# A change to a kernel

A Trainium2 kernel in Tile. Each change is traced through the code before it is run; then its result is given, and at the end why.

## The inputs

From the reference program:

~~~python
D_MODEL = 2048
BATCH = 1
SEQ = 256
DEPTH = 2
GRID_W = 64
CTX_LEN = 256
N_MIXERS = 3
HEAD_DIM = 128
N_HEADS = D_MODEL // HEAD_DIM
N_KV_HEADS = 4
GQA_GROUP = N_HEADS // N_KV_HEADS
Q_BLOCK = 128
ROPE_THETA = 10000.0
D_FF = -(-8 * D_MODEL // (3 * 256)) * 256
HYENA_EMB = 33
HYENA_ORDER = 64
HYENA_FAST_DECAY = 0.3
HYENA_SLOW_DECAY = 1.5
HYENA_TARGET = 1e-2
N_MOD = 6
NORM_EPS = 1e-6
F32 = jnp.float32
kernel_name = 'hybrid_hyena_shortconv_gqa_dit_trunk'
_drawn_inputs = setup_inputs
def setup_inputs(seed: int = 0) -> dict:
    key = jax.random.key(seed)
    n_a = len(range(0, DEPTH, N_MIXERS))
    n_b = len(range(1, DEPTH, N_MIXERS))
    n_c = len(range(2, DEPTH, N_MIXERS))
    keys = iter(jax.random.split(key, 40))
    def nrm(shape, scale):
        return jax.random.normal(next(keys), shape, F32) * scale
    d, f = D_MODEL, D_FF
    qkv_cols = (N_HEADS + 2 * N_KV_HEADS) * HEAD_DIM
    return {
        'x': nrm((BATCH, SEQ, d), 1.0),
        'c': nrm((BATCH, d), 1.0),
        'ctx': nrm((BATCH, CTX_LEN, d), 1.0),
        'c_ctx': nrm((d,), 1.0),
        'norm1_g': 1.0 + nrm((DEPTH, d), 0.02),
        'norm2_g': 1.0 + nrm((DEPTH, d), 0.02),
        'w_mod': nrm((DEPTH, d, N_MOD * d), 0.5 * d ** -0.5),
        'b_mod': nrm((DEPTH, N_MOD * d), 0.02),
        'ffn_w_gate': nrm((DEPTH, d, f), d ** -0.5),
        'ffn_w_up': nrm((DEPTH, d, f), d ** -0.5),
        'ffn_w_down': nrm((DEPTH, f, d), f ** -0.5),
        'hy_w_in': nrm((n_a, d, 3 * d), d ** -0.5),
        'hy_b_in': nrm((n_a, 3 * d), 0.02),
        'hy_short_w': nrm((n_a, 3, 3 * d), 3 ** -0.5),
        'hy_short_b': nrm((n_a, 3 * d), 0.02),
        'hy_f_w1': nrm((n_a, HYENA_EMB, HYENA_ORDER), HYENA_EMB ** -0.5),
        'hy_f_b1': nrm((n_a, HYENA_ORDER), 0.1),
        'hy_f_w2': nrm((n_a, HYENA_ORDER, HYENA_ORDER), HYENA_ORDER ** -0.5),
        'hy_f_b2': nrm((n_a, HYENA_ORDER), 0.1),
        'hy_f_w3': nrm((n_a, HYENA_ORDER, HYENA_ORDER), HYENA_ORDER ** -0.5),
        'hy_f_b3': nrm((n_a, HYENA_ORDER), 0.1),
        'hy_f_w4': nrm((n_a, HYENA_ORDER, 2 * d), 0.01),
        'hy_f_freq': 1.0 + nrm((n_a, HYENA_ORDER), 0.02),
        'hy_skip': nrm((n_a, d), 1.0),
        'hy_w_out': nrm((n_a, d, d), d ** -0.5),
        'hy_b_out': nrm((n_a, d), 0.02),
        'sc_w_in': nrm((n_b, d, 3 * d), d ** -0.5),
        'sc_conv_w': nrm((n_b, 3, d), 3 ** -0.5),
        'sc_w_out': nrm((n_b, d, d), d ** -0.5),
        'at_w_qkv': nrm((n_c, d, qkv_cols), d ** -0.5),
        'at_q_g': 1.0 + nrm((n_c, HEAD_DIM), 0.02),
        'at_k_g': 1.0 + nrm((n_c, HEAD_DIM), 0.02),
        'at_w_o': nrm((n_c, d, d), d ** -0.5),
        'final_g': 1.0 + nrm((d,), 0.02),
    }
def setup_inputs(seed=0):
    import zlib
    import numpy as np
    out = dict(_drawn_inputs(seed))
    spreads = {}
    factors = {'norm1_g': 2.882,
     'norm2_g': 6.739,
     'hy_b_in': 3.446,
     'hy_short_b': 3.93,
     'hy_f_b1': 3.921,
     'hy_f_b2': 3.534,
     'hy_f_b3': 2.883,
     'hy_f_freq': 8.0,
     'hy_b_out': 45.847,
     'final_g': 8.09}
    for name, (base, spread) in spreads.items():
        noise = np.random.default_rng([zlib.crc32(name.encode()), seed]).standard_normal(out[name].shape)
        drawn = base * np.exp(spread * noise) if base else spread * noise
        out[name] = jnp.asarray(drawn.astype(out[name].dtype))
    for name, factor in factors.items():
        out[name] = (out[name] * factor).astype(out[name].dtype)
    return out
~~~

## The kernel

This version passes the check below. Parts that the changes do not touch are left out, as marked.

~~~python
import math
from contextlib import ExitStack, nullcontext
import numpy as np
import concourse.bass as bass
import concourse.tile as tile
from concourse import mybir
from concourse.masks import make_identity
from concourse._compat import with_exitstack
F32 = mybir.dt.float32
F32R = mybir.dt.float32r
I32 = mybir.dt.int32
AF = mybir.ActivationFunctionType
ALU = mybir.AluOpType
P = 128
D = 2048
KT = D // P
T = 256
FF = 5632
NFA, NFB = 24, 20
G = 4
EPS = 1e-6
# ... lines 22 to 38 stand in the diff
PI2_1 = 6.28125
PI2_2 = 0.0019350051879882812
PI2_3 = 2.0 * math.pi - PI2_1 - PI2_2
_VEC = [
    ("n1g", 2 * KT), ("n2g", 2 * KT), ("bmod", 2 * 6 * KT), ("hbin", 3 * KT),
    ("hsw", 9 * KT), ("hsb", 3 * KT), ("hbo", KT), ("scw", 3 * KT), ("fg", KT),
]
NV = sum(n for _, n in _VEC)
VOFF = {}
_o = 0
for _n, _c in _VEC:
# ... lines 50 to 64 stand in the diff
    def urgent(n):
        return tc.high_priority(n) if n else nullcontext()
    def nm(s):
        uid[0] += 1
        return f"{s}_{uid[0]}"
    def S(shape, dt=F32, name="s"):
        return slot.tile(shape, dt, tag="slot", name=nm(name))
    def t1(name="t1", dt=F32):
        return tmp.tile([P, T], dt, tag="t1", name=nm(name))
    def t2(name="t2", dt=F32):
        return tmp.tile([P, 512], dt, tag="t2", name=nm(name), bufs=4)
# ... lines 76 to 99 stand in the diff
    ones = cst.tile([P, P], F32, name="ones")
    nc.vector.memset(ones, 1.0)
    ident = cst.tile([P, P], F32, name="ident")
# ... lines 103 to 110 stand in the diff
    NU = 4
    upad = []
    for i in range(NU):
        u = cst.tile([P, T + 2], F32, name=f"upad{i}")
        nc.gpsimd.memset(u, 0.0)
        upad.append(u)
    ucount = [0]
# ... lines 118 to 120 left out
    macc, mval, msc = {}, {}, {}
    for l in range(2):
        for m in range(6):
            macc[l, m] = cst.tile([P, KT, 2], F32, name=f"macc{l}_{m}")
            mval[l, m] = cst.tile([P, KT], F32, name=f"mval{l}_{m}")
# ... lines 126 to 135 left out
    for kb in range(4):
        for m in (1, 0):
            for kt in range(4 * kb, 4 * kb + 4):
                for h in range(2):
                    fin = (kt == 4 * kb + 3 and h == 1)
                    mod_list.append((0, m, kt, h, (4 * kb, 4 * kb + 4) if fin else None))
    for l, ms in ((0, (2,)), (0, (4, 3)), (0, (5,)), (1, (1, 0)), (1, (2,)), (1, (4, 3)), (1, (5,))):
        for kb in range(4):
# ... lines 144 to 148 left out
    def emit_mods(n):
        for _ in range(n):
            if mod_pos[0] >= len(mod_list):
                return
            l, m, kt, h, fin = mod_list[mod_pos[0]]
            mod_pos[0] += 1
            r = rawp.tile([P, 1024], F32, tag="raw", name=nm("mraw"))
            nc.sync.dma_start(out=r, in_=A["wm"][l, m, kt, h])
            nc.vector.scalar_tensor_tensor(
                out=r, in0=r, scalar=1.0, in1=cb[:, h * 1024:(h + 1) * 1024],
                op0=ALU.mult, op1=ALU.mult, accum_out=macc[l, m][:, kt, h:h + 1])
            if fin:
                mod_finish(l, m, *fin)
    def mods_through(n):
        emit_mods(max(0, n - mod_pos[0]))
    mod_end = {(e[0], e[1], e[2] // 4): i + 1 for i, e in enumerate(mod_list)}
    def need_mods(l, m, kb=3):
        mods_through(mod_end[l, m, kb])
    def split(dst_hi, dst_lo, src):
# ... lines 168 to 186 stand in the diff
        emit_mods(n)
    bg = []
    def flush_bg():
        while bg:
            bg.pop(0)()
    def next_chunk():
        i = spos[0]
        spos[0] += 1
        while semit[0] < min(i + LA + 1, len(stream)):
            emit_chunk(semit[0])
            semit[0] += 1
# ... lines 198 to 221 stand in the diff
        for _ in range(3):
# ... lines 223 to 229 stand in the diff
            for i, c in enumerate(cols):
                nc.tensor.matmul(p[:, h:h + 1], c, ones[:, 0:1], start=(i == 0), stop=(i == len(cols) - 1))
# ... lines 232 to 244 stand in the diff
        def fin(raw=False):
            q = ps("pr")
            nc.tensor.matmul(q[:, 0:T], ones, d, start=True, stop=True)
            if raw:
                return q[:, 0:T]
            r = cst.tile([P, T], F32, tag="rstd", name=nm("rstd"), bufs=1)
            nc.scalar.copy(out=r, in_=q[:, 0:T])
            return r
        return fin
    class Acc:
        def __init__(self):
            self.t = None
        def add(self, x4):
            sq = S([P, 4, T], F32, "sq")
            nc.scalar.activation(out=sq, in_=x4, func=AF.Square)
            h = t2("sqh").rearrange("p (a b) -> p a b", a=2)
            nc.vector.tensor_tensor(out=h, in0=sq[:, 0:2, :], in1=sq[:, 2:4, :], op=ALU.add)
            if self.t is None:
                self.t = S([P, 2, T], F32, "ssacc")
# ... lines 264 to 282 stand in the diff
            kt = 4 * kb + j
# ... lines 284 to 312 stand in the diff
    def load_filter(b):
        w4 = S([P, 512], F32, "w4")
        nc.sync.dma_start(out=w4, in_=A["w4"][b])
        sk = tmp.tile([1, 512], F32, tag="t2", name=nm("skip"), bufs=4)
        nc.sync.dma_start(out=sk, in_=A["hy_skip"][0:1, b * 512:(b + 1) * 512])
        w4t.append(w4)
        skt.append(sk)
    def sin_task(i):
        if i == 0:
            st0["h"] = sin_layer(fw1, zT, 0, L_ORD)
        elif i == 1:
            st0["h"] = sin_layer(fw2, st0["h"], 1, L_ORD)
# ... lines 325 to 331 stand in the diff
    x0 = []
    def load_x(kb):
# ... lines 334 to 352 stand in the diff
        nc.sync.dma_start(out=kdt["kd"], in_=A["k_kd"])
        kdt["dec"] = S([P, 2, 512], F32, "dec")
# ... lines 355 to 367 stand in the diff
        kt = S([P, 2, 512], F32, "Kspec")
        for j in range(2):
# ... lines 370 to 376 stand in the diff
        Kb[b].append(kt)
    def load_m():
        r = rawp.tile([P, 1024], F32, tag="raw", name=nm("draw"))
        nc.sync.dma_start(out=r, in_=A["k_m"])
        split(m_hi, m_lo, r)
    def a_task(kb):
        make_a(acts0, kb, x0[kb], st0["r"], 0, True)
    def seq(*steps):
        for s in steps:
            if isinstance(s, int):
# ... lines 387 to 398 stand in the diff
        a_task(kb)
    segs = []
# ... lines 401 to 407 stand in the diff
    def stage1(g):
        def run():
            pss = four_ps()
            lin(pss, a0, 0, KB1, True, True)
            pt = S([P, 4, T], F32, "part")
            for n in range(G):
                nc.scalar.activation(out=pt[:, n, :], in_=pss[n][:, 0:T], func=AF.Identity, bias=V("hbin", g * 4 + n))
            part[g] = pt
        return run
# ... lines 417 to 422 stand in the diff
        need_mods(0, 0, kb)
        a_task(kb)
    segs.insert(len(segs) - len(s1_groups) // 2 + 1, Seg(lambda: bg.append(lambda: late_act(2))))
    segs.append(Seg(lambda: late_act(3)))
    segs.append(Seg(load_m))
    def conv(u, out_ap, w, b_ap):
        c = t1("cv")
        if b_ap is None:
            nc.scalar.activation(out=c, in_=u[:, 1:T + 1], func=AF.Copy, scale=w(1))
# ... lines 432 to 438 left out
    x1c, x0c, vx, vT, Y, Z0 = {}, {}, {}, {}, {}, {}
    def stage2_part(g, dst, hooks={}):
        def run():
            pss = four_ps()
            lin(pss, a0, KB1, KT, True, True, hooks)
            pt = part.pop(g)
            o = S([P, 4, T], F32, "x1c")
            for n in range(G):
                u = next_upad()
                nc.vector.tensor_tensor(out=u[:, 1:T + 1], in0=pss[n][:, 0:T], in1=pt[:, n, :], op=ALU.add)
                hconv(u, o[:, n, :], g * 4 + n)
                if dst is vx:
                    nc.vector.tensor_tensor(out=o[:, n, :], in0=o[:, n, :], in1=x1c[g - 8][:, n, :], op=ALU.mult)
            dst[g % 4] = o
        return run
# ... lines 454 to 464 stand in the diff
    def seg_T(b):
        def run():
            h, l = S([P, 2, 512], F32R, "vTh"), S([P, 2, 512], F32R, "vTl")
            for t in range(2):
                pt = ps("pT")
                for n in range(G):
                    nc.tensor.transpose(out=pt[:, n * P:(n + 1) * P], in_=vx[b][:, n, t * P:(t + 1) * P], identity=ident)
                split(h[:, t, :], l[:, t, :], pt)
            vT[b] = (h, l)
        return run
    def seg_D(b):
        def run():
            h, l = vT.pop(b)
            U = []
            for f in range(4):
                pu = ps("pU")
                which, j = f // 2, f % 2
                for t in range(2):
                    c0 = which * 512 + t * 256 + j * P
                    wh, wl = m_hi[:, c0:c0 + P], m_lo[:, c0:c0 + P]
# ... lines 485 to 491 left out
            for j in range(2):
                for which in range(2):
                    a, c = t2("ym"), t2("yn")
                    k1, k2 = (Kc, Ks) if which == 0 else (Ks, Kc)
# ... lines 496 to 501 left out
    def seg_I(b):
        def run():
            yh, yl = Y.pop(b)
            z = S([P, 4, T], F32, "z")
            for n in range(G):
                pz = ps("pz")
                o = pz[:, 0:T]
                i = 0
                for which in range(2):
                    for j in range(2):
                        c0 = which * 512 + j * 256
                        mh, ml = m_hi[:, c0:c0 + 256], m_lo[:, c0:c0 + 256]
                        wh = yh[which][:, j, n * P:(n + 1) * P]
                        wl = yl[which][:, j, n * P:(n + 1) * P]
                        nc.tensor.matmul(o, wh, mh, start=(i == 0), stop=False)
                        nc.tensor.matmul(o, wh, ml, start=False, stop=False)
# ... lines 518 to 538 stand in the diff
            xt = S([P, 4, T], F32, "xres")
            nc.sync.dma_start(out=xt, in_=A["xT"][:, 4 * kb:4 * kb + 4, :])
            xres.append(xt)
    def bias_xres(ng):
        need_mods(0, 2, ng)
        gb = cst.tile([P, 4], F32, tag="gb", name=nm("gb"), bufs=2)
        nc.vector.tensor_tensor(out=gb, in0=mval[0, 2][:, 4 * ng:4 * ng + 4], in1=V("hbo", 4 * ng, 4), op=ALU.mult)
        for j in range(4):
            xa = xres[ng][:, j, :]
# ... lines 548 to 557 stand in the diff
            self.l, self.key = l, key
            self.sc, self.sh = (1, 0) if first else (4, 3)
            self.first = first
            self.h, self.lo = {}, {}
            self.done = 0
            self.pts = []
            entries[key] = self
        def prep(self, i):
            l, k0, n = self.l, 3 * i, min(3, KD - 3 * i)
            need_mods(l, self.sh, (k0 + n - 1) // 4)
            f = S([P, 3, XW], F32, "xs")[:, 0:n, :]
            for j in range(n):
                kt = k0 + j
                nc.scalar.activation(out=f[:, j, 0:T], in_=xres[kt // 4][:, kt % 4, :], func=AF.Copy,
                                     scale=msc[l, self.sc][:, kt:kt + 1])
            nc.vector.tensor_copy(out=f[:, :, T:XW],
                                  in_=mval[l, self.sh][:, k0:k0 + n].unsqueeze(2).to_broadcast([P, n, XW - T]))
            self.h[i], self.lo[i] = S([P, 3, XW], F32R, "xsh")[:, 0:n, :], S([P, 3, XW], F32R, "xsl")[:, 0:n, :]
            split(self.h[i], self.lo[i], f)
        def after(self, ng):
            while 3 * self.done < KD and PREP <= ng:
# ... lines 579 to 598 stand in the diff
            if i == 0:
                hooks = {HS: self.stats}
            else:
                hooks = {HR: self.stats2}
                for j, kb in enumerate(order[:3 - HR]):
                    hooks[HR + 1 + j] = lambda kb=kb: self.act(kb)
            lin(pss, self.rhs, 0, KD, True, True, hooks, XW)
# ... lines 606 to 608 left out
            pt = S([P, 4, T], F32, "pt")
# ... lines 610 to 618 left out
    def plain_part(rhs, k1):
        pss = four_ps()
        lin(pss, rhs, 0, k1, True, True)
        pt = S([P, 4, T], F32, "pt")
        for n in range(G):
            nc.scalar.copy(out=pt[:, n, :], in_=pss[n][:, 0:T])
        return pt, None
    def combine(o, acc, pc, n):
        pt, col = pc
        if col is None:
            nc.vector.tensor_tensor(out=o, in0=acc, in1=pt[:, n, :], op=ALU.add)
        else:
# ... lines 631 to 645 stand in the diff
            entries[key].after(ng)
        if key == "fin" and ng < 3:
            bg.append(lambda: final_scale(ng))
    def wout_seg(name, ng, ks, rhs, l, gate, key, nk, box, mods):
        k0, k1 = ks
# ... lines 651 to 664 stand in the diff
    segs.append(w0(0, (0, 12)))
    segs.append(Seg(seg_I(3)))
    segs.append(w0(0, (12, 16)))
    for ng in range(1, 4):
        segs.append(w0(ng, (0, 16)))
    def ffn(l, key_in, key_out, mods, mods0, nsplit):
        H, part2 = {}, {}
        en = Entry(l, False, key_in)
        def gu_part(g):
            def run():
                part2[g] = en.group(g, (0, 1) if nsplit > 2 else (2, 3, 0, 1)) if g < 2 else plain_part(en.get, KD)
            return Seg(run, [A["wgu"][l, g, c] for c in range(KD // 2)], mods0 if g > 1 else 0.0)
        def gu(g, k0):
            def run():
                if nsplit > 2 and g == 0:
# ... lines 680 to 700 stand in the diff
        f0 = 0
        for ph, nf in enumerate((NFA, NFB)):
# ... lines 703 to 717 stand in the diff
    ffn(0, "n2_0", "n1_1", MF0, MA, NSPLIT)
    e1 = Entry(1, True, "n1_1")
    gcS, cvS, Z1, psc = {}, {}, {}, {}
    def sc_part(i):
        def run():
            psc[i] = e1.group(i, (2, 3, 0, 1))
        return Seg(run, [A["sw_in"][(4, 8)[i], c] for c in range(KD // 2)], 0.0)
    segs.append(sc_part(0))
    segs.append(sc_part(1))
    def sc_seg(kind, b):
# ... lines 728 to 767 stand in the diff
    ffn(1, "n2_1", "fin", 0.2, 0.0, 2)
    def final_scale(kb):
        for j in range(4):
            xa = xres[kb][:, j, :]
# ... lines 772 to 778 stand in the diff
                nc.vector.tensor_tensor(out=o, in0=xres[kb][:, 2 * c:2 * c + 2, :],
                                        in1=r.unsqueeze(1).to_broadcast([P, 2, T]), op=ALU.mult)
# ... lines 781 to 788 stand in the diff
def _chunks(w):
    k, n = w.shape
    return np.ascontiguousarray(
        w.reshape(k // 256, 2, P, n // 512, 512).transpose(3, 0, 2, 1, 4)).reshape(n // 512, k // 256, P, 1024)
def _cols(v):
    return np.ascontiguousarray(v.reshape(-1, P).T)
def _shape_constants():
# ... lines 796 to 799 left out
    fb = np.linspace(1e-4, bands - 1, bands).astype(f32)[None, :]
# ... lines 801 to 807 left out
    dcol = np.exp(-t.astype(np.float64) * step * 512.0 * np.arange(4)[None, :]).astype(f32)
# ... lines 809 to 812 left out
    kd = np.concatenate([pack(np.cos(np.outer(lag, th))), pack(np.sin(np.outer(lag, th)))], axis=1)
# ... lines 814 to 821 left out
def kernel(**inputs):
# ... lines 823 to 825 left out
    arr = {
# ... lines 827 to 841 left out
        "wgu": np.stack([
            _chunks(np.stack([I["ffn_w_gate"][l].reshape(D, FF // 256, 256),
                              I["ffn_w_up"][l].reshape(D, FF // 256, 256)], axis=2).reshape(D, 2 * FF))
            for l in range(2)]),
        "wd": np.stack([_chunks(I["ffn_w_down"][l]) for l in range(2)]),
        "w4": np.ascontiguousarray(I["hy_f_w4"][0].reshape(L_ORD, 2, 4, 512).transpose(2, 1, 0, 3)).reshape(4, P, 512),
    }
    for k in ("hy_f_w1", "hy_f_w2", "hy_skip"):
        arr[k] = np.ascontiguousarray(I[k])
    arr.update(_shape_constants())
    nc = bacc.Bacc("TRN2", target_bir_lowering=False, num_devices=1)
# ... lines 853 to 859 stand in the diff
    return np.ascontiguousarray(got.transpose(2, 1, 0).reshape(1, T, D))
~~~

## The check

Each version is built for the chip and then run in the instruction-level simulator with its race detector on. The run must end, and the outputs must be finite and agree with the reference within bounds. A version can fail by a data race, a semaphore race, a deadlock, NaN or inf, wrong values, a read of memory that it has not written, or a refusal by the build. The simulator fills memory that was never written with NaN and refuses most reads of bytes that still belong to an earlier tile. Tile gives a tile its slot at its first write; tiles of one tag take their slots in the order in which the code first writes them, while other ready work may be reordered; a deadlock over slots is found when the kernel is built.

## Change 1, to the kernel above

~~~diff
--- before.py
+++ after.py
@@ -22,17 +22,17 @@
 L_EMB = 33
 L_ORD = 64
 KB1 = 8
+NLO = 4
 KD = 8
 NSPLIT = 10
-HM = 0.6
-HMO = 0.8
+HM = 0.5
+HMO = 1.0
 PREP = 2
-MF0, MA, ML1 = 0.57, 0.9, 0.66
+NX0 = 0
+MF0, MA, ML1 = 0.58, 0.9, 0.6
 HP = 0
 HS, HR = 2, 1
 HT, HD, HI = 1, 1, 4
-NAT = 0
-NATZ = 0
 XW = T + 2
 RSQRT_MAGIC = float(0x5F3759DF)
 ROUND_MAGIC = 12582912.0
@@ -50,15 +50,15 @@
     VOFF[_n] = _o
     _o += _c
 class Seg:
-    def __init__(self, fn, chunks=(), mods=0.0, native=0):
-        self.fn, self.chunks, self.mods, self.native = fn, list(chunks), mods, native
+    def __init__(self, fn, chunks=(), mods=0.0):
+        self.fn, self.chunks, self.mods = fn, list(chunks), mods
 @with_exitstack
 def trunk_kernel(ctx: ExitStack, tc: tile.TileContext, A, out):
     nc = tc.nc
     cst = ctx.enter_context(tc.tile_pool(name="cst", bufs=1))
     rawp = ctx.enter_context(tc.tile_pool(name="rawp", bufs=7))
-    hilo = ctx.enter_context(tc.tile_pool(name="hilo", bufs=3))
-    slot = ctx.enter_context(tc.tile_pool(name="slot", bufs=29))
+    hilo = ctx.enter_context(tc.tile_pool(name="hilo", bufs=4))
+    slot = ctx.enter_context(tc.tile_pool(name="slot", bufs=28))
     tmp = ctx.enter_context(tc.tile_pool(name="tmp", bufs=6))
     psp = ctx.enter_context(tc.tile_pool(name="psp", bufs=8, space=bass.MemoryType.PSUM))
     uid = [0]
@@ -76,24 +76,28 @@
     def ps(name="ps"):
         return psp.tile([P, 512], F32, tag="ps", name=nm(name))
     crow = []
-    for i in range(2):
-        r = S([1, 1024], F32, "crow")
-        nc.sync.dma_start(out=r, in_=A["c"][:, i * 1024:(i + 1) * 1024])
-        crow.append(r)
-    zT = cst.tile([L_EMB, T], F32, name="zT")
+    def load_c():
+        for i in range(2):
+            r = S([1, 1024], F32, "crow")
+            nc.sync.dma_start(out=r, in_=A["c"][:, i * 1024:(i + 1) * 1024])
+            crow.append(r)
+    fpar, fhid = S([P, 1024], F32, "fpar"), S([P, 1024], F32, "fhid")
+    zT = fpar[0:L_EMB, 0:T]
+    fw1 = fpar[0:L_EMB, 256:256 + L_ORD]
+    fw2 = fpar[0:L_ORD, 384:384 + L_ORD]
+    fw3 = fpar[0:L_ORD, 512:512 + P]
+    fcol = cst.tile([P, 4], F32, name="fcol")
     nc.sync.dma_start(out=zT, in_=A["k_zT"])
-    fw1 = cst.tile([L_EMB, L_ORD], F32, name="fw1")
     nc.sync.dma_start(out=fw1, in_=A["hy_f_w1"][0])
-    fcol = cst.tile([P, 4], F32, name="fcol")
     nc.sync.dma_start(out=fcol, in_=A["f_cols"])
-    fw2 = cst.tile([L_ORD, L_ORD], F32, name="fw2")
+    load_c()
     nc.sync.dma_start(out=fw2, in_=A["hy_f_w2"][0])
-    fw3 = cst.tile([L_ORD, P], F32, name="fw3")
     nc.sync.dma_start(out=fw3, in_=A["f_w3x2"])
     vec = cst.tile([P, NV], F32, name="vec")
-    nc.sync.dma_start(out=vec, in_=A["vecs"])
     dcol = cst.tile([P, 2, 4], F32, name="dcol")
-    nc.sync.dma_start(out=dcol, in_=A["k_dcol"])
+    def load_cols():
+        nc.sync.dma_start(out=dcol, in_=A["k_dcol"])
+        nc.sync.dma_start(out=vec, in_=A["vecs"])
     def V(name, i=0, n=1):
         o = VOFF[name] + i
         return vec[:, o:o + n]
@@ -103,8 +107,10 @@
     make_identity(nc, ident)
     epsc = cst.tile([P, 1], F32, name="epsc")
     nc.vector.memset(epsc, EPS)
+    fb = cst.tile([P, 3], F32, name="fb")
+    nc.vector.tensor_scalar(out=fb, in0=fcol[:, 0:3], scalar1=fcol[:, 3:4], scalar2=None, op0=ALU.mult)
     cb = cst.tile([P, D], F32, name="cb")
-    for i in range(4):
+    def c_task(i):
         pc = ps("pc")
         nc.tensor.matmul(pc, ones[0:1, :], crow[i // 2][:, (i % 2) * 512:(i % 2 + 1) * 512], start=True, stop=True)
         nc.scalar.activation(out=cb[:, i * 512:(i + 1) * 512], in_=pc, func=AF.Silu)
@@ -168,19 +174,16 @@
         nc.scalar.copy(out=dst_hi, in_=src)
         nc.vector.tensor_tensor(out=dst_lo, in0=src, in1=dst_hi.bitcast(F32), op=ALU.subtract)
     stream, spos, semit, ready = [], [0], [0], {}
-    LA = 2
+    LA = 3
     credit = [0.0]
     def emit_chunk(i):
-        ap, mods, native = stream[i]
+        ap, mods = stream[i]
         r = rawp.tile([P, 1024], F32, tag="raw", name=nm("wraw"))
         nc.sync.dma_start(out=r, in_=ap)
-        if native:
-            ready[i] = (r, None)
-        else:
-            hi = hilo.tile([P, 1024], F32R, tag="hi", name=nm("whi"))
-            lo = hilo.tile([P, 1024], F32R, tag="lo", name=nm("wlo"))
-            split(hi, lo, r)
-            ready[i] = (hi, lo)
+        hi = hilo.tile([P, 1024], F32R, tag="hi", name=nm("whi"))
+        lo = hilo.tile([P, 1024], F32R, tag="lo", name=nm("wlo"), bufs=NLO)
+        split(hi, lo, r)
+        ready[i] = (hi, lo)
         credit[0] += mods
         n = int(credit[0])
         credit[0] -= n
@@ -198,24 +201,24 @@
         if bg:
             bg.pop(0)()
         return ready.pop(i)
-    def lin(pss, rhs, k0, k1, start, stop, hooks={}, w=T):
+    def lin(pss, rhs, k0, k1, start, stop, hooks={}, w=T, wide=False):
         for kc in range(k0, k1, 2):
             hi, lo = next_chunk()
             if (kc - k0) // 2 in hooks:
                 hooks[(kc - k0) // 2]()
             for kk in range(2):
-                xh, xl = rhs(kc + kk)
+                xh, xl, both = rhs(kc + kk)
                 for n in range(G):
                     o = pss[n][:, 0:w]
                     c0 = kk * 512 + n * P
                     st = start and kc == k0 and kk == 0
                     sp = stop and kc + 2 >= k1 and kk == 1
-                    if lo is None:
-                        nc.tensor.matmul(o, hi[:, c0:c0 + P], xh, start=st, stop=sp)
-                        continue
                     wh, wl = hi[:, c0:c0 + P], lo[:, c0:c0 + P]
-                    nc.tensor.matmul(o, wh, xh, start=st, stop=False)
-                    nc.tensor.matmul(o, wh, xl, start=False, stop=False)
+                    if wide:
+                        nc.tensor.matmul(pss[n], wh, both, start=st, stop=False)
+                    else:
+                        nc.tensor.matmul(o, wh, xh, start=st, stop=False)
+                        nc.tensor.matmul(o, wh, xl, start=False, stop=False)
                     nc.tensor.matmul(o, wl, xh, start=False, stop=sp)
     def rsqrt_steps(v, y, a, b):
         nc.vector.tensor_scalar(out=y.bitcast(I32), in0=v.bitcast(I32), scalar1=-0.5, scalar2=RSQRT_MAGIC, op0=ALU.mult, op1=ALU.add)
@@ -223,7 +226,15 @@
             nc.vector.tensor_tensor(out=a, in0=y, in1=y, op=ALU.mult)
             nc.vector.scalar_tensor_tensor(out=b, in0=a, scalar=-0.5, in1=v, op0=ALU.mult, op1=ALU.mult)
             nc.vector.scalar_tensor_tensor(out=y, in0=b, scalar=1.5, in1=y, op0=ALU.add, op1=ALU.mult)
-    def rstd_from(parts):
+    def rsqrt_pool(v, y, a, b):
+        g = nc.gpsimd
+        g.tensor_scalar(out=y.bitcast(I32), in0=v.bitcast(I32), scalar1=-0.5, scalar2=RSQRT_MAGIC, op0=ALU.mult, op1=ALU.add)
+        for _ in range(3):
+            g.tensor_tensor(out=a, in0=y, in1=y, op=ALU.mult)
+            g.tensor_tensor(out=b, in0=a, in1=v, op=ALU.mult)
+            g.tensor_scalar(out=a, in0=b, scalar1=-0.5, scalar2=1.5, op0=ALU.mult, op1=ALU.add)
+            g.tensor_tensor(out=y, in0=y, in1=a, op=ALU.mult)
+    def rstd_from(parts, tail):
         p = ps("pss")
         for h in range(2):
             cols = [t[:, j, h * P:(h + 1) * P] for t in parts for j in range(t.shape[1])]
@@ -232,13 +243,7 @@
         rs = cst.tile([P, 4, 2], F32, tag="rs", name=nm("rs"), bufs=2)
         v, y, a, b = rs[:, 0, :], rs[:, 1, :], rs[:, 2, :], rs[:, 3, :]
         nc.scalar.activation(out=v, in_=p[:, 0:2], func=AF.Identity, scale=1.0 / D, bias=epsc)
-        g = nc.gpsimd
-        g.tensor_scalar(out=y.bitcast(I32), in0=v.bitcast(I32), scalar1=-0.5, scalar2=RSQRT_MAGIC, op0=ALU.mult, op1=ALU.add)
-        for _ in range(3):
-            g.tensor_tensor(out=a, in0=y, in1=y, op=ALU.mult)
-            g.tensor_tensor(out=b, in0=a, in1=v, op=ALU.mult)
-            g.tensor_scalar(out=a, in0=b, scalar1=-0.5, scalar2=1.5, op0=ALU.mult, op1=ALU.add)
-            g.tensor_tensor(out=y, in0=y, in1=a, op=ALU.mult)
+        (rsqrt_steps if tail else rsqrt_pool)(v, y, a, b)
         d = t1("rdiag")
         for h in range(2):
             nc.scalar.activation(out=d[:, h * P:(h + 1) * P], in_=ident, func=AF.Copy, scale=y[:, h:h + 1])
@@ -264,19 +269,20 @@
                 nc.vector.tensor_copy(out=self.t, in_=h)
             else:
                 nc.vector.tensor_tensor(out=self.t, in0=self.t, in1=h, op=ALU.add)
-        def rstd(self):
-            return rstd_from([self.t])
-    def act_tiles(nat=0):
-        n = (KT - nat + 3) // 4
-        hs = [S([P, 4, T], F32R, "ah") for _ in range(n)]
-        ls = [S([P, 4, T], F32R, "al") for _ in range(n)]
-        full = {}
-        if nat:
-            t = S([P, 4, T], F32, "af")
-            full = {KT - nat + i: t[:, i, :] for i in range(nat)}
-        return hs, ls, full
-    def getter(hs, ls, full):
-        return lambda k: (full[k], None) if k in full else (hs[k // 4][:, k % 4, :], ls[k // 4][:, k % 4, :])
+        def rstd(self, tail=False):
+            return rstd_from([self.t], tail)
+    def pairs(n, name):
+        ts = [S([P, 2, 2, T], F32R, name) for _ in range(n // 2)]
+        def get(k):
+            t = ts[k // 2]
+            return t[:, k % 2, 0, :], t[:, k % 2, 1, :], t[:, k % 2, :, :].rearrange("p a b -> p (a b)")
+        get.ts = ts
+        return get
+    def fold(p, o):
+        b = t1("fb")
+        nc.scalar.copy(out=b, in_=p[:, T:2 * T])
+        nc.vector.tensor_tensor(out=o, in0=p[:, 0:T], in1=b, op=ALU.add)
+        return o
     def make_a(acts, kb, xt, rstd, l, first):
         sc, sh = (1, 0) if first else (4, 3)
         for j in range(4):
@@ -284,29 +290,26 @@
             u = t1("an")
             nc.vector.scalar_tensor_tensor(out=u, in0=xt[:, j, :], scalar=msc[l, sc][:, kt:kt + 1], in1=rstd,
                                            op0=ALU.mult, op1=ALU.mult)
-            if kt in acts[2]:
-                nc.scalar.activation(out=acts[2][kt], in_=u, func=AF.Identity, bias=mval[l, sh][:, kt:kt + 1])
-                continue
-            hi = acts[0][kb][:, j, :]
+            hi, lo, _ = acts(kt)
             nc.scalar.activation(out=hi, in_=u, func=AF.Identity, bias=mval[l, sh][:, kt:kt + 1])
-            nc.vector.scalar_tensor_tensor(out=acts[1][kb][:, j, :], in0=u, scalar=mval[l, sh][:, kt:kt + 1],
+            nc.vector.scalar_tensor_tensor(out=lo, in0=u, scalar=mval[l, sh][:, kt:kt + 1],
                                            in1=hi.bitcast(F32), op0=ALU.add, op1=ALU.subtract)
     def sin_layer(w, rhs, bcol, n):
         p = ps("pf")
         nc.tensor.matmul(p[:n, :T], w, rhs, start=True, stop=True)
         y = tmp.tile([n, T], F32, tag="t1", name=nm("fy"))
-        nc.vector.tensor_scalar(out=y, in0=p[:n, :T], scalar1=fcol[:n, bcol:bcol + 1], scalar2=fcol[:n, 3:4],
-                                op0=ALU.add, op1=ALU.mult)
+        g = nc.vector
+        g.tensor_scalar(out=y, in0=p[:n, :T], scalar1=fcol[:n, 3:4], scalar2=fb[:n, bcol:bcol + 1], op0=ALU.mult, op1=ALU.add)
         k = tmp.tile([n, T], F32, tag="t1", name=nm("fk"))
-        nc.vector.tensor_scalar(out=k, in0=y, scalar1=1.0 / (2 * math.pi), scalar2=ROUND_MAGIC, op0=ALU.mult, op1=ALU.add)
-        nc.vector.tensor_scalar(out=k, in0=k, scalar1=-ROUND_MAGIC, scalar2=None, op0=ALU.add)
+        g.tensor_scalar(out=k, in0=y, scalar1=1.0 / (2 * math.pi), scalar2=ROUND_MAGIC, op0=ALU.mult, op1=ALU.add)
+        g.tensor_scalar(out=k, in0=k, scalar1=-ROUND_MAGIC, scalar2=None, op0=ALU.add)
         for c in (PI2_1, PI2_2, PI2_3):
-            nc.vector.scalar_tensor_tensor(out=y, in0=k, scalar=-c, in1=y, op0=ALU.mult, op1=ALU.add)
-        nc.vector.tensor_scalar(out=y, in0=y, scalar1=3.1415925, scalar2=-3.1415925, op0=ALU.min, op1=ALU.max)
-        h = cst.tile([n, T], F32, tag=f"fh{n}", name=nm("fh"), bufs=1)
+            g.scalar_tensor_tensor(out=y, in0=k, scalar=-c, in1=y, op0=ALU.mult, op1=ALU.add)
+        g.tensor_scalar(out=y, in0=y, scalar1=3.1415925, scalar2=-3.1415925, op0=ALU.min, op1=ALU.max)
+        h = fhid[0:n, bcol * T:(bcol + 1) * T]
         nc.scalar.activation(out=h, in_=y, func=AF.Sin)
         return h
-    acts0 = act_tiles(NAT)
+    acts0 = pairs(KT, "ax")
     m_hi, m_lo = S([P, 1024], F32R, "mh"), S([P, 1024], F32R, "ml")
     Kb, w4t, skt = [], [], []
     st0 = {}
@@ -325,7 +328,7 @@
         else:
             h = sin_layer(fw3, st0["h"], 2, P)
             nc.gpsimd.memset(h[L_ORD:P, 0:1], 0.0)
-            hn = cst.tile([P, T], F32, name="hneg")
+            hn = fhid[:, 3 * T:4 * T]
             nc.scalar.copy(out=hn[0:L_ORD, :], in_=h[0:L_ORD, :])
             nc.scalar.activation(out=hn[L_ORD:P, :], in_=h[L_ORD:P, :], func=AF.Copy, scale=-1.0)
             st0["hs"] = (h, hn)
@@ -334,19 +337,19 @@
         xt = S([P, 4, T], F32, "xin")
         nc.sync.dma_start(out=xt, in_=A["xT"][:, 4 * kb:4 * kb + 4, :])
         x0.append(xt)
+    sq0 = []
     def sq_task(kb):
-        if kb == 0:
-            st0["pss"] = ps("pss0")
         sq = S([P, 4, T], F32, "sq0")
         nc.scalar.activation(out=sq, in_=x0[kb], func=AF.Square)
-        for j in range(4):
-            nc.tensor.matmul(st0["pss"][:, 0:T], ones, sq[:, j, :], start=(kb == 0 and j == 0), stop=(kb == 3 and j == 3))
+        sq0.append(sq)
+        if kb:
+            nc.gpsimd.tensor_tensor(out=sq0[0], in0=sq0[0], in1=sq, op=ALU.add)
     def rstd_task():
-        v = S([P, T], F32, "rv")
-        y = cst.tile([P, T], F32, tag="rstd", name=nm("rstd"), bufs=1)
-        nc.vector.tensor_scalar(out=v, in0=st0["pss"][:, 0:T], scalar1=1.0 / D, scalar2=EPS, op0=ALU.mult, op1=ALU.add)
-        rsqrt_steps(v, y, S([P, T], F32, "ra"), S([P, T], F32, "rb"))
-        st0["r"] = y
+        h = t2("sqh").rearrange("p (a b) -> p a b", a=2)
+        nc.vector.tensor_tensor(out=h, in0=sq0[0][:, 0:2, :], in1=sq0[0][:, 2:4, :], op=ALU.add)
+        st0["fin"] = rstd_from([h], False)
+    def rfin_task():
+        st0["r"] = st0["fin"]()
     kdt = {}
     def load_k():
         kdt["kd"] = S([P, 1024], F32, "kd")
@@ -355,13 +358,13 @@
         nc.sync.dma_start(out=kdt["dec"], in_=A["k_decay"])
     def kfil_task(b, t):
         if t == 0:
-            st0["k"] = [S([P, 2, 512], F32, "kfil") for _ in range(2)]
+            st0["k", b] = [S([P, 2, 512], F32, "kfil") for _ in range(2)]
         for which in range(2):
             p = ps("pkf")
             nc.tensor.matmul(p, st0["hs"][which][:, t * P:(t + 1) * P], w4t[b], start=True, stop=True)
-            c = st0["k"][which][:, t, :]
-            nc.vector.scalar_tensor_tensor(out=c, in0=p, scalar=dcol[:, t, b:b + 1], in1=kdt["dec"][:, t, :],
-                                           op0=ALU.mult, op1=ALU.mult)
+            c = st0["k", b][which][:, t, :]
+            nc.scalar.activation(out=c, in_=p, func=AF.Copy, scale=dcol[:, t, b:b + 1])
+            (nc.gpsimd if which else nc.vector).tensor_tensor(out=c, in0=c, in1=kdt["dec"][:, t, :], op=ALU.mult)
             if which == 0 and t == 0:
                 nc.gpsimd.tensor_tensor(out=c[0:1, :], in0=c[0:1, :], in1=skt[b], op=ALU.add)
     def kspec_task(b, which):
@@ -370,7 +373,7 @@
             pk = ps("pk")
             for t in range(2):
                 c0 = which * 512 + t * 256 + j * P
-                nc.tensor.matmul(pk, kdt["kd"][:, c0:c0 + P], st0["k"][which][:, t, :], start=(t == 0), stop=(t == 1))
+                nc.tensor.matmul(pk, kdt["kd"][:, c0:c0 + P], st0["k", b][which][:, t, :], start=(t == 0), stop=(t == 1))
             nc.scalar.activation(out=kt[:, j, :], in_=pk, func=AF.Copy, scale=1.0 / T)
         if which == 0:
             Kb.append([])
@@ -387,12 +390,14 @@
                 emit_mods(s)
             else:
                 s[0](*s[1:])
-    seq((load_x, 0), 2, (sin_task, 0), (load_x, 1), 1, (sin_task, 1), (load_x, 2), (load_filter, 0), 1,
-        (sin_task, 2), (load_k,), (load_x, 3), 1, (sq_task, 0), 1, (kfil_task, 0, 0), (sq_task, 1), 1, (kfil_task, 0, 1),
-        (sq_task, 2), (load_filter, 1), 1, (kspec_task, 0, 0), 1, (kspec_task, 0, 1), (sq_task, 3), 1,
-        (kfil_task, 1, 0), 2, (kfil_task, 1, 1), (load_filter, 2), 1, (rstd_task,), (kspec_task, 1, 0), 2, (kspec_task, 1, 1), 2,
-        (kfil_task, 2, 0), 2, (kfil_task, 2, 1), (load_filter, 3), 1, (kspec_task, 2, 0), 2, (kspec_task, 2, 1), 2,
-        (kfil_task, 3, 0), (a_task, 0), 1, (kfil_task, 3, 1), 2, (kspec_task, 3, 0), 2, (kspec_task, 3, 1))
+    seq((load_x, 0), (load_x, 1), (load_x, 2), (load_x, 3), (load_filter, 0), (load_k,), 1, (load_cols,),
+        (sin_task, 0), (sq_task, 0), (sin_task, 1), (sq_task, 1), (sin_task, 2), (sq_task, 2), (sq_task, 3),
+        (c_task, 0), (c_task, 1), (c_task, 2), (c_task, 3), (load_filter, 1), 1, (load_filter, 2),
+        (kfil_task, 0, 0), 1, (kfil_task, 0, 1), 1, (kfil_task, 1, 0), 1, (kfil_task, 1, 1), 1,
+        (kspec_task, 0, 0), 1, (kspec_task, 0, 1), 1, (load_filter, 3),
+        (kfil_task, 2, 0), 1, (rstd_task,), 1, (kfil_task, 2, 1), 1, (kspec_task, 1, 0), 2, (rfin_task,), (kspec_task, 1, 1), 2,
+        (kfil_task, 3, 0), 1, (a_task, 0), (kfil_task, 3, 1), 2, (kspec_task, 2, 0), 3, (kspec_task, 2, 1), 3,
+        (kspec_task, 3, 0), 2, (kspec_task, 3, 1))
     mods_through(32)
     rstd0 = st0["r"]
     for kb in range(1, KB1 // 4):
@@ -401,7 +406,7 @@
     X = {}
     def four_ps():
         return [ps() for _ in range(G)]
-    a0 = getter(*acts0)
+    a0 = acts0
     part = {}
     def win_chunks(g, c0, c1):
         return [A["hw_in"][g, c] for c in range(c0, c1)]
@@ -417,6 +422,7 @@
     s1_groups = []
     for b in range(4):
         s1_groups += [4 + b, 8 + b]
+    s1_groups += range(NX0)
     for g in s1_groups:
         segs.append(Seg(stage1(g), win_chunks(g, 0, KB1 // 2), mods=8.0 / len(s1_groups)))
     def late_act(kb):
@@ -454,11 +460,15 @@
     def stage2_x0(g, hooks={}):
         def run():
             pss = four_ps()
-            lin(pss, a0, 0, KT, True, True, hooks)
+            lin(pss, a0, KB1 if g < NX0 else 0, KT, True, True, hooks)
+            pt = part.pop(g, None)
             o = S([P, 4, T], F32, "x0c")
             for n in range(G):
                 u = next_upad()
-                nc.scalar.activation(out=u[:, 1:T + 1], in_=pss[n][:, 0:T], func=AF.Identity, bias=V("hbin", g * 4 + n))
+                if pt is not None:
+                    nc.vector.tensor_tensor(out=u[:, 1:T + 1], in0=pss[n][:, 0:T], in1=pt[:, n, :], op=ALU.add)
+                else:
+                    nc.scalar.activation(out=u[:, 1:T + 1], in_=pss[n][:, 0:T], func=AF.Identity, bias=V("hbin", g * 4 + n))
                 hconv(u, o[:, n, :], g * 4 + n)
             x0c[g] = o
         return run
@@ -518,21 +528,20 @@
                         nc.tensor.matmul(o, wl, mh, start=False, stop=(i == 3))
                         i += 1
                 nc.vector.tensor_tensor(out=z[:, n, :], in0=o, in1=x0c[b][:, n, :], op=ALU.mult)
-            zh, zl = S([P, 4, T], F32R, "zh"), S([P, 4, T], F32R, "zl")
-            m = G - (NATZ if b == 3 else 0)
-            if m:
-                split(zh[:, 0:m, :], zl[:, 0:m, :], z[:, 0:m, :])
-            Z0[b] = (zh, zl, z)
+            zp = pairs(4, "zx")
+            for i in range(2):
+                split(zp.ts[i][:, :, 0, :], zp.ts[i][:, :, 1, :], z[:, 2 * i:2 * i + 2, :])
+            Z0[b] = zp
         return run
     for b in range(4):
         hx1 = {HT: seg_T(b - 1)} if b else {}
         hv = {HD: seg_D(b - 1)} if b else {}
-        hx0 = {HI: seg_I(b - 1)} if b else {}
+        hx0 = {(min(HI, 3) if b < NX0 else HI): seg_I(b - 1)} if b else {}
         if b == 3:
             hx0[1], hx0[6] = seg_T(3), seg_D(3)
         segs.append(Seg(stage2_part(4 + b, x1c, hx1), win_chunks(4 + b, KB1 // 2, KT // 2), mods=HM))
         segs.append(Seg(stage2_part(8 + b, vx, hv), win_chunks(8 + b, KB1 // 2, KT // 2), mods=HM))
-        segs.append(Seg(stage2_x0(b, hx0), win_chunks(b, 0, KT // 2), mods=HM))
+        segs.append(Seg(stage2_x0(b, hx0), win_chunks(b, KB1 // 2 if b < NX0 else 0, KT // 2), mods=HM))
     xres = []
     def load_xres():
         for kb in range(4):
@@ -548,10 +557,7 @@
             nc.scalar.activation(out=xa, in_=xa, func=AF.Identity, bias=gb[:, j:j + 1])
     segs.append(Seg(load_xres))
     def z0(k):
-        zh, zl, z = Z0[k // 4]
-        if k >= KT - NATZ:
-            return z[:, k % 4, :], None
-        return zh[:, k % 4, :], zl[:, k % 4, :]
+        return Z0[k // 4](k % 4)
     acc_box, entries = {}, {}
     class Entry:
         def __init__(self, l, first, key):
@@ -579,20 +585,20 @@
                 bg.append(lambda i=self.done: self.prep(i))
                 self.done += 1
         def rhs(self, k):
-            return self.h[k // 3][:, k % 3, :], self.lo[k // 3][:, k % 3, :]
+            return self.h[k // 3][:, k % 3, :], self.lo[k // 3][:, k % 3, :], None
         def stats(self):
             with urgent(HP):
                 self.fin = acc_box[self.key].rstd()
         def stats2(self):
             with urgent(HP):
                 self.r = self.fin()
-            self.acts = act_tiles()
+            self.acts = pairs(KT, "ax")
         def act(self, kb, hp=0):
             need_mods(self.l, self.sh, kb)
             with urgent(hp):
                 make_a(self.acts, kb, xres[kb], self.r, self.l, self.first)
         def get(self, k):
-            return getter(*self.acts)(k)
+            return self.acts(k)
         def group(self, i, order):
             flush_bg()
             pss = four_ps()
@@ -631,15 +637,16 @@
             nc.vector.scalar_tensor_tensor(out=o, in0=acc, scalar=col[:, n:n + 1], in1=pt[:, n, :],
                                            op0=ALU.add, op1=ALU.add)
         return o
-    def resid(pss, ng, l, gate, key):
+    def resid(pss, ng, l, gate, key, wide):
         with urgent(HP if ng == 3 and key is not None else 0):
-            resid_now(pss, ng, l, gate, key)
-    def resid_now(pss, ng, l, gate, key):
+            resid_now(pss, ng, l, gate, key, wide)
+    def resid_now(pss, ng, l, gate, key, wide):
         for n in range(G):
             kt = ng * 4 + n
             xa = xres[kt // 4][:, kt % 4, :]
-            nc.vector.scalar_tensor_tensor(out=xa, in0=pss[n][:, 0:T], scalar=mval[l, gate][:, kt:kt + 1], in1=xa,
-                                           op0=ALU.mult, op1=ALU.add)
+            for c in range(2 if wide else 1):
+                nc.vector.scalar_tensor_tensor(out=xa, in0=pss[n][:, c * T:(c + 1) * T], scalar=mval[l, gate][:, kt:kt + 1],
+                                               in1=xa, op0=ALU.mult, op1=ALU.add)
         if key is not None:
             acc_box.setdefault(key, Acc()).add(xres[ng])
         if key in entries:
@@ -651,14 +658,13 @@
         def run():
             if k0 == 0:
                 box[ng] = four_ps()
-            lin(box[ng], rhs, k0, k1, k0 == 0, k1 == nk)
+            lin(box[ng], rhs, k0, k1, k0 == 0, k1 == nk, wide=(l == 1))
             if k1 == nk:
                 need_mods(l, gate, ng)
                 if key == "n2_0":
                     bias_xres(ng)
-                resid(box.pop(ng), ng, l, gate, key)
-        return Seg(run, [A[name][ng, c] for c in range(k0 // 2, k1 // 2)], mods,
-                   NATZ // 2 if name == "hw_out" and k1 == nk else 0)
+                resid(box.pop(ng), ng, l, gate, key, l == 1)
+        return Seg(run, [A[name][ng, c] for c in range(k0 // 2, k1 // 2)], mods)
     box0 = {}
     def w0(ng, ks):
         return wout_seg("hw_out", ng, ks, z0, 0, 2, "n2_0", KT, box0, HMO)
@@ -680,21 +686,21 @@
                     en.act(2)
                     en.act(3)
                 pss = four_ps()
-                lin(pss, en.get, k0, KT, True, True)
-                if g % 2 == 0:
-                    H[g // 2] = (S([P, 4, T], F32R, "hh"), S([P, 4, T], F32R, "hl"))
-                hh, hl = H[g // 2]
-                c = (g % 2) * 2
+                wide = k0 == 0
+                lin(pss, en.get, k0, KT, True, True, wide=wide)
+                H[g] = pairs(2, "hx")
                 ht = t2("ht")
-                v = [p[:, 0:T] for p in pss]
                 if k0:
                     pc = part2.pop(g)
-                    v = [combine(t1("cg"), v[n], pc, n) for n in range(G)]
+                    v = [combine(t1("cg"), pss[n][:, 0:T], pc, n) for n in range(G)]
+                else:
+                    v = [fold(pss[n], t1("cg")) for n in range(G)]
                 for j in range(2):
                     sg = t1("sg")
                     nc.scalar.activation(out=sg, in_=v[j], func=AF.Silu)
                     nc.vector.tensor_tensor(out=ht[:, j * T:(j + 1) * T], in0=v[2 + j], in1=sg, op=ALU.mult)
-                split(hh[:, c:c + 2, :], hl[:, c:c + 2, :], ht.rearrange("p (a b) -> p a b", a=2))
+                hx = H[g].ts[0]
+                split(hx[:, :, 0, :], hx[:, :, 1, :], ht.rearrange("p (a b) -> p a b", a=2))
             return Seg(run, [A["wgu"][l, g, c] for c in range(k0 // 2, KT // 2)], mods)
         for g in range(nsplit):
             segs.append(gu_part(g))
@@ -703,15 +709,13 @@
             for g in range(f0 // 2, (f0 + nf) // 2):
                 segs.append(gu(g, KD if g < nsplit else 0))
             def h(k, f0=f0):
-                k += f0
-                hh, hl = H[k // 4]
-                return hh[:, k % 4, :], hl[:, k % 4, :]
+                return H[(k + f0) // 2](k % 2)
             for ng in range(4):
                 def run(ng=ng, h=h, nf=nf, ph=ph):
                     pss = four_ps()
-                    lin(pss, h, 0, nf, True, True)
+                    lin(pss, h, 0, nf, True, True, wide=True)
                     need_mods(l, 5, ng)
-                    resid(pss, ng, l, 5, key_out if ph == 1 else None)
+                    resid(pss, ng, l, 5, key_out if ph == 1 else None, True)
                 segs.append(Seg(run, [A["wd"][l, ng, c] for c in range(f0 // 2, (f0 + nf) // 2)],
                                 mods if ng < 3 or ph == 0 else 0.0))
             f0 += nf
@@ -728,40 +732,43 @@
         k0 = KD if kind != "gb" and b == 0 else 0
         def run():
             pss = four_ps()
-            lin(pss, e1.get, k0, KT, True, True)
+            wide = k0 == 0
+            lin(pss, e1.get, k0, KT, True, True, wide=wide)
             if kind == "gc":
                 o = S([P, 4, T], F32, "gc")
                 for n in range(G):
                     if k0:
                         combine(o[:, n, :], pss[n][:, 0:T], psc[0], n)
                     else:
-                        nc.scalar.copy(out=o[:, n, :], in_=pss[n][:, 0:T])
+                        fold(pss[n], o[:, n, :])
                 gcS[b] = o
             elif kind == "xv":
                 o = S([P, 4, T], F32, "cvS")
                 for n in range(G):
                     u = next_upad()
-                    v = pss[n][:, 0:T]
+                    v = t1("cx")
                     if k0:
-                        v = combine(t1("cx"), v, psc[1], n)
+                        combine(v, pss[n][:, 0:T], psc[1], n)
+                    else:
+                        fold(pss[n], v)
                     nc.vector.tensor_tensor(out=u[:, 1:T + 1], in0=v, in1=gcS[b][:, n, :], op=ALU.mult)
                     conv(u, o[:, n, :], lambda j, n=n: V("scw", j * KT + b * 4 + n), None)
                 cvS[b] = o
             else:
-                zh, zl = S([P, 4, T], F32R, "zh"), S([P, 4, T], F32R, "zl")
+                zp = pairs(4, "zx")
                 z = cvS[b]
                 for n in range(G):
-                    nc.vector.tensor_tensor(out=z[:, n, :], in0=pss[n][:, 0:T], in1=z[:, n, :], op=ALU.mult)
-                split(zh, zl, z)
-                Z1[b] = (zh, zl)
+                    nc.vector.tensor_tensor(out=z[:, n, :], in0=fold(pss[n], t1("cz")), in1=z[:, n, :], op=ALU.mult)
+                for i in range(2):
+                    split(zp.ts[i][:, :, 0, :], zp.ts[i][:, :, 1, :], z[:, 2 * i:2 * i + 2, :])
+                Z1[b] = zp
         g = {"gb": 0, "gc": 4, "xv": 8}[kind] + b
         return Seg(run, [A["sw_in"][g, c] for c in range(k0 // 2, KT // 2)], ML1)
     for b in range(4):
         for kind in ("gc", "xv", "gb"):
             segs.append(sc_seg(kind, b))
     def z1(k):
-        zh, zl = Z1[k // 4]
-        return zh[:, k % 4, :], zl[:, k % 4, :]
+        return Z1[k // 4](k % 4)
     box1 = {}
     for ng in range(4):
         segs.append(wout_seg("sw_out", ng, (0, 16), z1, 1, 2, "n2_1", KT, box1, ML1 if ng < 3 else 0.0))
@@ -772,7 +779,7 @@
             nc.scalar.activation(out=xa, in_=xa, func=AF.Copy, scale=V("fg", kb * 4 + j))
     def final():
         final_scale(3)
-        r = acc_box["fin"].rstd()(raw=True)
+        r = acc_box["fin"].rstd(tail=True)(raw=True)
         for kb in range(4):
             for c in range(2):
                 o = S([P, 2, T], F32, "fo")
@@ -781,8 +788,8 @@
                 nc.sync.dma_start(out=out[:, 4 * kb + 2 * c:4 * kb + 2 * c + 2, :], in_=o)
     segs.append(Seg(final))
     for s in segs:
-        for i, ap in enumerate(s.chunks):
-            stream.append((ap, s.mods, i >= len(s.chunks) - s.native))
+        for ap in s.chunks:
+            stream.append((ap, s.mods))
     for s in segs:
         s.fn()
     assert spos[0] == len(stream) and mod_pos[0] == len(mod_list), (spos, len(stream), mod_pos, len(mod_list))
@@ -853,7 +860,7 @@
     A = {k: nc.dram_tensor(f"in_{k}", v.shape, mybir.dt.from_np(v.dtype), kind="ExternalInput").ap()
          for k, v in arr.items()}
     out = nc.dram_tensor("out_0", (P, KT, T), F32, kind="ExternalOutput").ap()
-    with tile.TileContext(nc) as tc:
+    with tile.TileContext(nc, schedule_with_timeline_sim=True) as tc:
         trunk_kernel(tc, A, out)
     r = run_bass_kernel_spmd(nc, [{f"in_{k}": v for k, v in arr.items()}], core_ids=[0])
     got = r.results[0]["out_0"]
~~~

### Trace

1. The diff, in its order.
 - Constants: `NLO = 4`, new HM/HMO/MF0/ML1, `NX0 = 0`; the native path goes.
 - Pools: hilo 3 to 4 bufs, slot 29 to 28.
 - Setup: `crow` loads move into `load_c`; zT/fw1/fw2/fw3 become slices of slot tile `fpar`; `fhid` holds the sine outputs; `vec`/`dcol` loads move into `load_cols`; `fb` is new; the four writes of `cb` move into `c_task(i)`.
 - Stream: LA 2 to 3. `lin` takes triples and gains `wide`, a 512-column matmul on `both`.
 - Statistics: `rsqrt_pool` is split out, `rstd_from` gains `tail`, and the first norm goes through `sq0` and `rstd_from`.
 - Operands: `pairs` replaces hi/lo tiles; `fold` adds the two PSUM halves.
 - Filter: per-b `kfil`; the decay multiply is split over ScalarE, VectorE and GpSimd.
 - The `seq` order is rewritten.
 - Stage2 gains the `NX0` cases; Z0/Z1, ffn, sc and resid are adapted to `pairs`/`wide`; TileContext gets a scheduling flag.

2. Space. hilo gains one hi and one lo tile, 4096 bytes each: +8192. slot loses one 4096. From cst go zT 1024, fw1 256, fw2 256, fw3 512, fh64 1024, fh128 1024, hneg 1024, which is 5120. `fb` adds 12, padded perhaps to 32. Net is about -992 bytes, so the total shrinks.

3. `fpar` and `fhid`: is any slice read before it is written? zT is [0:33, 0:256], fw1 [0:33, 256:320], fw2 [0:64, 384:448], fw3 [0:64, 512:640]; each has its own DMA ahead of `sin_task`. `h = fhid[0:n, bcol * T:...]` writes columns 0:256, 256:512 and 512:768, and `hn` writes 768:1024 in two partition halves. Every later read names one of these ranges. `fb` reads `fcol`, whose DMA stands above it. All have writers first.

4. `wide`. `nc.tensor.matmul(pss[n], wh, both, start=st, stop=False)` has 512 fp32 output columns, one 2 KiB bank, the Trainium skill's (PSUM page) limit for one matmul. `st` is true only at kc == k0, kk == 0, and that first matmul covers the whole bank, so both halves begin by overwriting. The third product, `wl` by `xh`, adds into 0:256 only. `fold` sums 0:256 and 256:512, giving wh·xh + wl·xh + wh·xl, the same three terms as before. Its VectorE add takes one input from PSUM and the other from `b` in SBUF. The missing stop on the upper half is harmless on hardware, since that page gives `last_mm` no observable effect.

5. `wide` callers. `resid` with wide runs c = 0, 1, adding both halves times the gate into `xa`. `wout_seg` uses wide for l == 1, where `z1` returns `Z1[k // 4](k % 4)`, a triple. `Entry.rhs` returns None as the third element, and its `lin` call is narrow. In the ffn, H is indexed per group, `H[(k + f0) // 2](k % 2)`; f0 is 0 or 24, both even, so the parity holds.

6. GpSimd operands. `rsqrt_pool` works on `rs` in SBUF, and the `sq0` adds and the decay product for which == 1 are SBUF only. The PSUM reader in `kfil_task` is ScalarE. No GpSimd operand lies in PSUM.

7. The first norm. `rstd_task` makes h [P, 2, 256], and `rstd_from([h], False)` iterates its two j slices. `rfin_task` sets `st0["r"]` before `(a_task, 0)`. Modulation columns needed by `a_task(0)`: kb = 0 takes m = 1 and m = 0, 8 entries each, so 16. Integers in `seq` before it run 1, 2, 3, 4, 5, 6, 7, 8, 9, 10, 11, 13, 15, 16. Exactly 16 have been emitted, so msc and mval exist.

8. `cb`. The moved block requires asking who writes `cb` before each reader. Its only printed writer is now `c_task`: `nc.scalar.activation(out=cb[:, i * 512:(i + 1) * 512], in_=pc, func=AF.Silu)`. Its calls stand in `seq`: `(c_task, 0), (c_task, 1), (c_task, 2), (c_task, 3)`, after the sin and sq tasks. Its reader is `emit_mods`: `in1=cb[:, h * 1024:(h + 1) * 1024]`.

9. The start of `seq`, run by hand. `load_x` 0 to 3, `(load_filter, 0)`, `(load_k,)`, then `1`. An integer takes `emit_mods(s)`, so emit_mods(1) runs here. mod_list[0] is (0, 1, 0, 0, None): kb 0, m = 1, kt = 0, h = 0. It allocates `r`, starts the DMA and issues at once the VectorE op reading `cb[:, 0:1024]`. At that point no instruction has written cb; `c_task(0)` and `c_task(1)`, which fill columns 0:512 and 512:1024, come several entries later. Only the tile() call for cb stands earlier.

10. Could anything reorder the write ahead? Dependencies come from traced access order: the read comes first, so the later writes are ordered behind it as write-after-read. The scheduler cannot turn that into read-after-write. Could an omitted line write cb? Lines 118-120 and 126-135 are untouched by the change, and in the old code the loop just above already filled cb; the printed lines give no other writer. The following integer, after `(load_filter, 1)`, emits (0, 1, 0, 1), which reads cb[:, 1024:2048] after all four c_tasks. So exactly one modulation product is at fault.

11. Consequence. The product goes into `macc[0, 1][:, 0, 0:1]`, which feeds the scale of channel tile 0 and then every activation. Before any value could be compared, the instruction has read 4 KiB per partition that nobody wrote, from a tile that by the slot rule has no slot yet.

12. Forecast. Spaces, PSUM halves, slices and the count of 16 close. The early `1` in `seq`, ahead of the four `c_task` entries, makes a read of unwritten `cb` on every schedule. It should surface as a read of never-written memory; NaN downstream or a refusal at build would be secondary forms of the same fault.

Verdict before the run: it reads memory that it has not written, or goes out of bounds (chance of passing: 4 in 100).

### Result

The version read memory that it had not written, or went out of bounds.

~~~text
RuntimeError: Attempt to read data for sbuf tensor cb_98 (id: 17) accessed memory that's uninitialized
~~~

## Trying a fix

Step 9 of the trace found this fault. The tensor `cb_98` in the message is the tile `cb`, and the uninitialized read is the `in1` operand of the product issued by the `1` that `seq` places before `(load_cols,)`, ahead of all four `c_task` entries.

~~~diff
--- before.py
+++ after.py
@@ -391,7 +391,7 @@
             else:
                 s[0](*s[1:])
-    seq((load_x, 0), (load_x, 1), (load_x, 2), (load_x, 3), (load_filter, 0), (load_k,), 1, (load_cols,),
+    seq((load_x, 0), (load_x, 1), (load_x, 2), (load_x, 3), (load_filter, 0), (load_k,), (load_cols,),
         (sin_task, 0), (sq_task, 0), (sin_task, 1), (sq_task, 1), (sin_task, 2), (sq_task, 2), (sq_task, 3),
-        (c_task, 0), (c_task, 1), (c_task, 2), (c_task, 3), (load_filter, 1), 1, (load_filter, 2),
+        (c_task, 0), (c_task, 1), (c_task, 2), (c_task, 3), 1, (load_filter, 1), 1, (load_filter, 2),
         (kfil_task, 0, 0), 1, (kfil_task, 0, 1), 1, (kfil_task, 1, 0), 1, (kfil_task, 1, 1), 1,
         (kspec_task, 0, 0), 1, (kspec_task, 0, 1), 1, (load_filter, 3),
~~~

Every modulation product now follows the four writes of `cb`, and the count before `(a_task, 0)` stays at 16, so its modulation columns exist. No tile or byte is added. The remaining risk is a fault hidden by the first: `slot` fell from 29 to 28, and around `seg_D(0)` eight operand tiles, eight spectra, two matrices, five parts and the spectral products come close to that number, partly on left-out lines. Chance of passing: 66 in 100.

The patched version passed the check.

The pass confirms that the order of the first product was the fault, and that the slot shortage which the forecast feared, partly from left-out lines, does not stop this version (not run on a chip). The patch cures the read and keeps every task. In traced order the load and the product of the first modulation entry now stand after the sine and square tasks. Putting the four `c_task` entries before the old `1` would also remove this read of unwritten bytes (that order was not run).

## Why change 1 failed

The deciding rule is that a reader needs an earlier writer in program order. Tile takes its dependencies from the traced order, so a write traced after the read can only wait for it; the kernel's code and the message bear this out. In the passing kernel `for i in range(4):` filled `cb` during setup, before any `emit_mods`.

The result on a chip would be harmed too: the product would use whatever bytes lay in `cb`, and its sum goes to `macc[0, 1]`, from which the modulation is taken (chip not run).

The trace in hindsight. Steps 8 and 9 decided it, and they hold. The recount agrees: 16 entries before `(a_task, 0)`, 4096 bytes per partition read, 5120 bytes freed in `cst`, a net of about -992. Step 10 leaned on left-out lines for the absence of another writer; the message confirms that none wrote all of the read bytes in time. As step 12 forecast, the fault surfaced as a read of never-written memory, before any comparison of values. The trace named no second fault, and the patched version, which passed, showed none.

To carry over. When a setup loop that fills a constant tile is turned into tasks of a hand-ordered list, find that tile's first reader in the list, including readers hidden behind plain integers such as `emit_mods` counts, and check that every task which fills the bytes it reads stands before it.
